# A change to a kernel

A Trainium2 kernel in Tile. Each change is traced through the code before it is run; then its result is given, and at the end why.

## The inputs

From the reference program:

~~~python
D_MODEL = 1024
BATCH = 1
SEQ = 256
DEPTH = 1
LA_HEADS = 4
LA_DK = 128
LA_DV = 128
LA_QK = LA_HEADS * LA_DK
LA_V = LA_HEADS * LA_DV
CONV_K = 4
CHUNK = 64
DIFF_HEADS = 4
DIFF_DH = 64
DIFF_DV = 2 * DIFF_DH
DIFF_QK = DIFF_HEADS * 2 * DIFF_DH
DIFF_V = DIFF_HEADS * DIFF_DV
Q_BLOCK = 128
NUM_BUCKETS = 32
MAX_DISTANCE = 128
D_MIX = LA_V + DIFF_V
SPLIT_SIZES = [3 * LA_QK if False else 2 * LA_QK + LA_V, LA_V, LA_HEADS, LA_HEADS, DIFF_QK, DIFF_QK, DIFF_V]
SPLIT_IDX = [int(s) for s in np.cumsum(SPLIT_SIZES)[:-1]]
IN_DIM = int(sum(SPLIT_SIZES))
LA_CONV_DIM = 2 * LA_QK + LA_V
D_FF = -(-(8 * D_MODEL // 3) // 256) * 256
NORM_EPS = 1e-6
GLA_HEADS = 4
GLA_DK = 64
GLA_DV = 128
GLA_LOWRANK = 16
GLA_TAU = 16.0
GLA_CHUNK = 64
MOBA_HEADS = 8
MOBA_DH = 64
MOBA_BLOCK = 256
MOBA_TOPK = 3
MOBA_QCHUNK = 128
REL_BUCKETS = 32
REL_MAX_DIST = 128
MEM_LEN = 256
MEM_HEADS = 4
MEM_DH = 128
N_GROUPS = 4
EXPERTS_PER_GROUP = 8
N_EXPERTS = N_GROUPS * EXPERTS_PER_GROUP
def setup_inputs(seed=0):
    out = dict(first_inputs(seed))
    for name, value in second_inputs(seed + 1).items():
        if name != "x":
            out[name + "_2"] = value
    return out
def setup_inputs(seed=0):
    import zlib
    import numpy as np
    out = dict(_drawn_inputs(seed))
    spreads = {}
    factors = {'lambda_q2': 2.771,
     'lambda_k2': 6.929,
     'g_mem_2': 7.671,
     'g_mix_2': 2.674,
     'g_gla_head_2': 3.499,
     'g_cross_2': 6.492,
     'b_router_group_2': 21.424,
     'b_router_expert_2': 57.512,
     'g_final_2': 8.049,
     'g_moe_2': 8.0}
    for name, (base, spread) in spreads.items():
        noise = np.random.default_rng([zlib.crc32(name.encode()), seed]).standard_normal(out[name].shape)
        drawn = base * np.exp(spread * noise) if base else spread * noise
        out[name] = __import__('jax').numpy.asarray(drawn.astype(out[name].dtype))
    for name, factor in factors.items():
        out[name] = (out[name] * factor).astype(out[name].dtype)
    return out
~~~

## The kernel

This version passes the check below. Parts that the changes do not touch are left out, as marked.

~~~python
import math
from contextlib import ExitStack
import numpy as np
import concourse.bass as bass
import concourse.tile as tile
from concourse import mybir
import concourse._compat as _compat
def _quiet(msg, *args, **kwargs):
    pass
_compat.warn_once_per_call_stack = _quiet
_compat.log.warn_once_per_call_stack = _quiet
F32 = mybir.dt.float32
# ... lines 13 to 19 left out
T, D = 256, 1024
NEG = -1.0e30
DFF = 2816
NE, DE = 32, 512
# ... lines 24 to 47 left out
    same = (s // 64) == (c // 64)
# ... lines 49 to 65 left out
    bk = t5_buckets()
    oh = np.zeros((33, 384), np.float32)
    for n in range(384):
        rel = min(n - 127, 255)
        oh[bk[rel] if rel >= 0 else 32, n] = 1.0 if rel >= 0 else NEG
    return oh
def colmajor(v):
    v = np.asarray(v)
    return v.reshape(-1, 128).T
def pack_small(I):
    g = lambda n: np.asarray(I[n])
    P = Pack()
    P.add("attn_norm", colmajor(g("attn_norm_w")[0]))
    P.add("ffn_norm", colmajor(g("ffn_norm_w")[0]))
    P.add("g_mix", colmajor(g("g_mix_2")[0]))
    P.add("g_cross", colmajor(g("g_cross_2")[0]))
    P.add("g_moe", colmajor(g("g_moe_2")[0]))
    P.add("g_mem", colmajor(g("g_mem_2")))
    P.add("conv", g("conv_w")[0].reshape(4, 12, 128).transpose(2, 1, 0))
    P.add("la_norm", g("la_norm_w")[0].reshape(128, 1))
    P.add("diff_norm", g("diff_norm_w")[0].reshape(128, 1))
    P.add("gla_norm", g("g_gla_head_2")[0].T)
    P.add("lam_q", np.stack([g("lambda_q1")[0], g("lambda_q2")[0]], 1))
    P.add("lam_k", np.stack([g("lambda_k1")[0], g("lambda_k2")[0]], 1))
    P.add("a_log", np.broadcast_to(g("a_log")[0], (128, 4)))
    P.add("dt_bias", np.broadcast_to(g("dt_bias")[0], (128, 4)))
    ba = np.zeros((1024, 8), np.float32)
    ba[:] = g("w_in")[0][:, 2048:2056]
    P.add("w_ba", ba.reshape(8, 128, 8).transpose(1, 0, 2))
    P.add("w_alr", g("w_in_2")[0][:, 1536:1552].reshape(8, 128, 16).transpose(1, 0, 2))
    P.add("w_alpha", np.concatenate([g("w_alpha_up_2")[0], g("b_alpha_2")[0][None]], 0))
    rb = np.concatenate([g("rel_bias"), g("rel_bias_2")], 1)
    P.add("rel_bias", np.concatenate([rb, np.ones((1, 12), np.float32)], 0))
    wr = np.concatenate([g("w_router_group_2")[0], g("w_router_expert_2")[0]], 1)
    P.add("w_rt", wr.reshape(8, 128, 36).transpose(1, 0, 2))
    P.add("b_rt", np.broadcast_to(np.concatenate([g("b_router_group_2")[0], g("b_router_expert_2")[0]]), (128, 36)))
    P.add("final_norm", colmajor(g("final_norm_w")))
    return P
RD = D ** -0.5
MEM = ((0, 1), (2,), (3,))
ORDER = ("k", "q", "v", "z", "dq", "dk", "dv")
TABLE = {AF.Exp: 0, AF.Ln: 1, AF.Silu: 2, AF.Sigmoid: 3}
TICK = 3413.0
WARM = 0.0
NS1 = 178
NWARM = 18
NKEEP = 5
NAFT = 1
NC1 = 128 + CAP
# ... lines 115 to 124 stand in the diff
           ("vector", "gpsimd"): 155, ("scalar", "gpsimd"): 170, ("gpsimd", "gpsimd"): 95}
    def __init__(self):
        self.free = dict.fromkeys(("tensor", "vector", "scalar", "gpsimd", "sync"), 0.0)
        self.dma, self.step = 0.0, 0.0
        self.tick, self.full, self.cols, self.recent = 0, False, 0.0, []
        self.table = None
        self.wr, self.rd = {}, {}
    def cost(self, eng, op, out, ins):
        n = 1
        for s in out.shape[1:]:
            n *= s
        if eng == "tensor":
            if op == "transpose":
                return max(56, 0.85 * n)
            m = ins[0].shape[-1]
            if ins[0].dtype == F32R:
                return max(109, 0.4225 * n)
            if m == 64:
                return max(80, n) if ins[0].shape[0] == 64 else max(110, 0.95 * n)
            return max(110 if m < 64 else 214, 1.68 * n)
        if n == 1 or op == "tensor_reduce":
            n = 1
            for s in ins[0].shape[1:] if ins else ():
                n *= s
        if eng == "scalar":
            return 0.714 * n + 150
        if eng == "vector":
            return n / 0.96 + (130 if any(i.space == PSUM for i in ins) else 65)
        return 0.84 * n + 36 if op == "memset" else 2.1 * n + 150
    def clock(self, t, c, n):
        k = int((t + c) / TICK)
        if k > self.tick:
            self.full = k == self.tick + 1 and self.cols >= 3300
            self.tick, self.cols = k, 0.0
        self.cols += n
        self.recent = [(a, b) for a, b in self.recent if a > t - TICK] + [(t, n)]
        return c if self.full else 2 * c
    def warm(self):
        t = self.free["tensor"]
        return sum(b for a, b in self.recent if a > t - TICK) >= WARM
    def at(self, ap, eng):
        t, e = self.wr.get(ap.tensor.name, (0.0, eng))
        return t + self.LAT.get((e, eng), 60 if e != eng else 0)
    def note(self, eng, op, args, kw):
        isap = lambda v: hasattr(v, "tensor") and hasattr(v, "ap")
        out = args[0]
        ins = [a for a in (*args[1:], *kw.values()) if isap(a)]
        t = self.free[eng]
        if op == "activation" and args[2] in TABLE and TABLE[args[2]] != self.table:
# ... lines 174 to 223 left out
class Stream:
    def __init__(self, K, plan):
# ... lines 226 to 235 left out
        self.after = lambda: None
        self.raw = [K.raw.tile([128, 2048], F32, name=f"wr{i}") for i in range(RAW)]
        self.hl = [[K.hl.tile([128, 1024], F32R, name=f"w{c}{i}") for c in "hl"] for i in range(HLB)]
    def load(self, upto=RAW):
        while self.loaded < len(self.units) and self.loaded < self.freed + upto:
            src, k, n = self.units[self.loaded]
            w = self.raw[self.loaded % RAW].rearrange("p (k n) -> p k n", n=n)
# ... lines 243 to 248 left out
    def split(self):
        name, u, k0, kk, n, last = self.pieces[self.nsplit]
        hi, lo = self.hl[self.nsplit % HLB]
        self.K.split(self.raw[u % RAW][:, k0 * n:(k0 + kk) * n], hi, lo)
# ... lines 253 to 256 left out
    def pump(self):
        m = self.K.m
        now = m.free["tensor"]
        while self.nsplit < min(self.used + HLB - 1, len(self.pieces)):
            u = self.pieces[self.nsplit][1]
            if u >= self.loaded or m.wr[self.raw[u % RAW].tensor.name][0] > max(now, m.free["vector"]):
# ... lines 263 to 266 left out
    def when(self):
        m = self.K.m
        i = self.used
        if i < self.nsplit:
            return m.at(self.hl[i % HLB][1], "tensor")
        u = self.pieces[i][1]
        return max(m.wr[self.raw[u % RAW].tensor.name][0] if u < self.loaded else 0.0, m.free["vector"]) + 2300
    def next(self, name):
# ... lines 275 to 279 left out
        _, _, _, kk, n, _ = self.pieces[i]
        hi, lo = (w.rearrange("p (k n) -> p k n", n=n) for w in self.hl[i % HLB])
        return hi, lo, kk
class Experts:
    def __init__(self, K, pool):
        self.K, self.slots, self.units, self.n, self.early = K, [], {}, 0, True
# ... lines 286 to 290 left out
        self.more(pool, range(NRE))
# ... lines 292 to 294 left out
    def fetch(self, slot, e, q, cut=False):
        nc, I = self.K.nc, self.K.I
# ... lines 297 to 309 left out
    def load(self, upto):
# ... lines 311 to 314 left out
        if self.n == len(self.order) - 2 and upto >= len(self.order):
# ... lines 316 to 319 left out
            for i, (w, _) in enumerate(two):
# ... lines 321 to 324 left out
class Trans:
    def __init__(self, K, pool, n, name, now=True):
        self.pool, self.n, self.name, self.h = pool, n, name, None
        self.half, self.scale, self.r, self.rb = [], [], None, None
        if now:
            self.make()
    def make(self):
        if self.h is None:
            self.h, self.l = ([self.pool.tile([128, 2, T], F32R, name=self.name + c, tag="g") for _ in range(self.n // 2)]
                              for c in "hl")
    def need(self, k):
        if self.half and k % 4 == 0:
            yield self.half[k // 4]
    def rbc(self, n=2):
        return self.rb[:, None, :].to_broadcast([128, n, T])
    def hi(self, k):
        return self.h[k // 2][:, k % 2]
    def lo(self, k):
        return self.l[k // 2][:, k % 2]
class K:
    def __init__(self, tc, nc, I, out, coff, soff, taps=None):
        self.tc, self.I, self.out = tc, I, out
# ... lines 347 to 387 left out
        while not all(c.done for c in until):
# ... lines 389 to 402 left out
    def take(self, n=1):
        while len(self.freeb) < n:
            yield (n,)
        b = [self.freeb.pop(0) for _ in range(n)]
# ... lines 407 to 469 left out
        for half in range(2):
            if half:
                for d in second:
                    yield d
            for n in range(2):
                k = 4 * half
                while k < 4 * half + 4:
                    yield self.S.when()
                    hi, lo, kk = self.S.next(name)
                    for t in range(2):
                        for k1 in range(kk):
                            self.rows(ps[n][t], x, k + k1, t, hi[:, k1], lo[:, k1], k + k1 == 0, k + k1 == 7)
                            yield 0
                        if k + kk == 8:
                            self.residual(ps[n][t], t, n, ss)
                    k += kk
                if half:
                    self.give(*ps[n])
                    self.finish(done[n])
    def finish(self, c):
        c.done, c.ready = True, self.m.step
    def residual(self, ps, t, n, ss):
        nc = self.nc
        xs = self.x[t][:, n * 512:(n + 1) * 512]
        nc.vector.tensor_tensor(xs, ps, xs, op=ALU.add)
        nc.scalar.activation(self.junk, xs, AF.Square, scale=RD, accum_out=ss[:, t, n:n + 1])
    def to_sb(self, x, dst, scale=1.0):
        nc = self.nc
        def f(i, b):
            o = dst[i]
            if len(b.shape) == 2:
                if len(o.shape) == 3:
                    o = o.rearrange("p a b -> p (a b)")
                nc.scalar.activation(o, b, AF.Copy, scale=x.r[:, i:i + 1])
            elif scale == 1.0:
                nc.vector.tensor_tensor(o, b, x.rbc(), op=ALU.mult)
            else:
                nc.vector.scalar_tensor_tensor(o, b, scale, x.rbc(), op0=ALU.mult, op1=ALU.mult)
        return f
    def rsqrt(self, out, in_, scale, eps):
        nc = self.nc
        nc.vector.tensor_scalar(out, in_, scale, eps, op0=ALU.mult, op1=ALU.add)
        nc.gpsimd.tensor_tensor(out, out, self.mhalf[:, :out.shape[1]], op=ALU.pow)
    def split(self, src, hi, lo):
        self.nc.scalar.activation(hi, src, AF.Copy)
        self.nc.vector.tensor_tensor(lo, src, hi.bitcast(F32), op=ALU.subtract)
    def const(self, name):
        o, n = self.coff[name]
        return self.cst[0][:, o:o + n] if o < NC1 else self.cst[1][:, o - NC1:o - NC1 + n]
    def small(self, name):
        o, n = self.soff[name]
        return self.sml[0][:, o:o + n] if o < NS1 else self.sml[1][:, o - NS1:o - NS1 + n]
    def row_bc(self, v, name):
        w = [self.g1([128, 512], name) for _ in range(2)]
        for n in range(2):
            self.nc.gpsimd.dma_start(w[n], bass.AP(tensor=v.tensor, offset=v.offset + n * 512, ap=[[0, 128], [1, 512]]))
        return w
    def g1(self, shape, name, dt=F32):
        return self.G1.tile(shape, dt, name=name, tag="g")
    def g2(self, shape, name, dt=F32):
        return self.G2.tile(shape, dt, name=name, tag="g")
    def sums(self):
        return self.sm.tile([128, 2, 2], F32, name="nss", tag="nss", bufs=8)
    def squares(self, x, ss, bank):
        nc = self.nc
        for n in range(2):
            for t in range(2):
                xs = x[t][:, n * 512:(n + 1) * 512]
                if t == 0 or n:
                    nc.scalar.activation(self.junk, xs, AF.Square, scale=RD, accum_out=ss[:, t, n:n + 1])
                else:
                    nc.vector.scalar_tensor_tensor(bank, xs, 1.0 / D, xs, op0=ALU.mult, op1=ALU.mult,
                                                   accum_out=ss[:, t, n:n + 1])
    def inv_rms(self, ss, t=slice(0, 2)):
        r = self.sm.tile([128, 2], F32, name="nr", tag="nr", bufs=8)[:, t]
        self.nc.vector.scalar_tensor_tensor(r, ss[:, t, 0], 1e-6, ss[:, t, 1], op0=ALU.add, op1=ALU.add)
        self.nc.gpsimd.tensor_tensor(r, r, self.mhalf[:, t], op=ALU.pow)
        return r
    def norm_chains(self, x, g, out, done, scale):
        out.half = [Chain(self.norm_half(x, n, g, out, done[n])) for n in range(2)]
        out.scale = [Chain(self.spread(out, scale))]
        return [scale, *out.half, *out.scale]
    def norm_half(self, x, n, g, out, after):
        nc = self.nc
        yield after
        out.make()
        for k in (4 * n, 4 * n + 2):
            bank = yield from self.take()
            b = bank.rearrange("p (k n) -> p k n", k=2)
            for kk in range(2):
                for t in range(2):
                    nc.tensor.transpose(b[:, kk, t * 128:(t + 1) * 128], x[t][:, (k + kk) * 128:(k + kk + 1) * 128], self.ident)
            yield
            self.gained(b, g, out, k)
            self.give(bank)
            yield 0
    def gained(self, b, g, out, k):
        gk = [g[:, k + kk:k + kk + 1] for kk in range(2)]
        for kk in range(2):
            self.nc.scalar.activation(out.hi(k + kk), b[:, kk], AF.Copy, scale=gk[kk])
        for kk in range(2):
            self.nc.vector.scalar_tensor_tensor(out.lo(k + kk), b[:, kk], gk[kk], out.hi(k + kk).bitcast(F32),
                                                op0=ALU.mult, op1=ALU.subtract)
    def rms(self, ss, out, after):
        for d in after:
            yield d
        out.r = self.inv_rms(ss)
        yield out.r
    def spread(self, out, scale):
        yield scale
        b = yield from self.take()
        for t in range(2):
            self.mm(b[:, t * 128:(t + 1) * 128], out.r[:, t:t + 1].to_broadcast([128, 128]), self.ident, True, True)
        rb = self.g1([128, T], "rb")
        yield
        self.nc.scalar.activation(rb, b[:, :T], AF.Copy)
        self.give(b)
        out.rb = rb
    def log1pexp(self, out, x, t1, t2, t3):
        nc = self.nc
        nc.vector.scalar_tensor_tensor(t1, x, -1.0, x, op0=ALU.mult, op1=ALU.min)
        yield t1
        nc.scalar.activation(t2, t1, AF.Exp)
        yield t2
        nc.vector.tensor_scalar(t1, t2, 1.0, None, op0=ALU.add)
        nc.vector.scalar_tensor_tensor(t2, t1, 1.0, t2, op0=ALU.subtract, op1=ALU.subtract)
        yield t1
        nc.scalar.activation(out, t1, AF.Ln)
        nc.scalar.activation(t3, out, AF.Exp, scale=-1.0)
        yield t3
        nc.vector.tensor_tensor(t2, t2, t3, op=ALU.mult)
        nc.vector.tensor_tensor(out, out, t2, op=ALU.subtract)
    def plan(self):
        I = self.I
        w1, w2 = I["w_in"][0], I["w_in_2"][0]
        wo, wo2, wco = I["w_out"][0], I["w_out_2"][0], I["w_co_2"][0]
        wgu, wd = I["w_gate_up"][0], I["w_down"][0]
        wkv, pg, pm = I["w_ckv_2"][0], I["w_proj_gla_2"][0], I["w_proj_moba_2"][0]
        cols = lambda w, c0, nk=8: [(w[k * 128:(k + 4) * 128, c0:c0 + 512], 4, 512) for k in range(0, nk, 4)]
        rows = lambda w, k0, k1: [(w[k * 128:(k + 2) * 128, :], 2, 1024) for k in range(k0, k1, 2)]
        outp = lambda w: [(w[h * 512:h * 512 + 512, n * 512:(n + 1) * 512], 4, 512) for h in range(2) for n in range(2)]
        mem = lambda i: [("mem", [(wkv[:, j * 256:(j + 1) * 256], 8, 256)]) for j in MEM[i]]
        start = dict(k=512, q=0, v=1024, z=1536, dq=2056, dk=2568, dv=3080)
        p = [*((n, cols(w1, start[n])) for n in ORDER),
             *mem(0), ("o1", outp(wo)), *mem(1)]
        nf = DFF // 256
        down = lambda f: ("f", [(wd[f * 256:(f + 1) * 256, :], 2, 1024)])
        for f in range(nf):
            p.append(("f", [(wgu[:, c:c + 256], 8, 256) for c in (f * 256, DFF + f * 256)]))
            if f:
                p.append(down(f - 1))
        p += [down(nf - 1), *mem(2), ("gqk", cols(w2, 0)), ("gv", cols(w2, 512)), ("gr", cols(w2, 1024)),
              ("qm", cols(w2, 1552)), ("km", cols(w2, 2064)), ("vm", cols(w2, 2576))]
        for h in range(2):
            p += [("zg", cols(w2, 3088 + h * 512)), ("zm", cols(w2, 4112 + h * 512))]
        for h in range(2):
            p += [("pg", cols(pg, h * 512, 4)), ("pm", cols(pm, h * 512, 4))]
        wcq = I["w_cq_2"][0]
        p += [("o2", outp(wo2))] + [("cq", [(wcq[:, c:c + 256], 8, 256)]) for c in (0, 256)] + [("o3", rows(wco, 0, 4))]
        return p
    def build(self):
        tc = self.tc
        with ExitStack() as top:
            P = lambda name, bufs, **kw: top.enter_context(tc.tile_pool(name=name, bufs=bufs, **kw))
            self.c = P("cst", 1)
            psum = P("psum", 1, space=PSUM)
            self.dram = P("dram", 1, space=DRAM)
            self.sm = P("sm", 2)
            top.enter_context(tc.manual_schedule())
            self.banks = [psum.tile([128, 512], F32, name=f"bank{i}") for i in range(8)]
            self.freeb, self.turn = list(self.banks), 0
# ... lines 641 to 646 stand in the diff
            self.raw = Q("raw", 1)
            with tc.tile_pool(name="g2a", bufs=NG2A, side="right") as self.G2:
                self.begin()
                self.block1_attn()
            self.experts = Experts(self, P("early", 1, side="right", reuse_waits="tile"))
            with tc.tile_pool(name="g2", bufs=NG2, side="right", reuse_waits="tile") as self.G2:
                self.S.after = lambda: self.experts.load(min(self.experts.n + NAFT, NRE))
                self.block1_ffn()
                out = self.mixer()
            self.rt = P("rt", 1, side="right", reuse_waits="tile")
            self.experts.more(P("rawt", 1, side="right", reuse_waits="tile"), range(NRT))
            self.S.after = lambda: self.experts.load(self.experts.n + NAFT)
            self.S.after()
            self.drive(self.norm_, [out])
            self.mem_attn()
            prj.close()
            A = P("moe", 1, side="left", reuse_waits="tile")
# ... lines 664 to 670 stand in the diff
        nc, I = self.nc, self.I
        self.mhalf = self.c.tile([128, 8], F32, name="mhalf")
        nc.gpsimd.memset(self.mhalf, -0.5)
        self.ones = self.c2.tile([128, 128], F32, name="ones")
        nc.gpsimd.memset(self.ones, 1.0)
        self.x = x = [self.c.tile([128, D], F32, name=f"x{t}") for t in range(2)]
        for t, q in enumerate((nc.sync, nc.scalar)):
            q.dma_start(x[t], I["x"][0, t * 128:(t + 1) * 128, :])
        self.cst = [self.c.tile([128, NC1], F32, name="cst1"),
                    self.c2.tile([128, I["consts"].shape[1] - NC1], F32, name="cst2")]
        self.sml = [self.c2.tile([128, NS1], F32, name="sml1"),
                    self.c2.tile([128, I["small"].shape[1] - NS1], F32, name="sml2")]
        nc.sync.dma_start(self.cst[0], I["consts"][:, :NC1])
        nc.sync.dma_start(self.sml[0], I["small"][:, :NS1])
        self.junk = self.c2.tile([128, 512], F32, name="junk")
        self.cut = self.c2.tile([128, 232], F32, name="cut")
        self.S = Stream(self, self.plan())
        self.S.load(2)
        nc.sync.dma_start(self.sml[1], I["small"][:, NS1:])
        nc.sync.dma_start(self.cst[1], I["consts"][:, NC1:])
        self.S.load()
        self.ident = self.const("ident")
        for _ in range(NWARM):
            self.mm(self.banks[0][:, :128], self.ones, self.ones, True, True)
    def bias_strip(self, after):
        nc = self.nc
        oh = self.g2([33, 384], "oneh")
        nc.sync.dma_start(oh, self.I["onehot"])
        yield after
        b = yield from self.take()
        self.mm(b[:12, :384], self.small("rel_bias")[:33], oh, True, True)
        s = self.g2([12, 384], "bts")
        nc.scalar.activation(s, b[:12, :384], AF.Copy)
        self.give(b)
        self.btd = self.dram.tile([12, 384], F32, name="btd", tag="btd")
        nc.gpsimd.dma_start(self.btd, s)
    def load_bias(self, h0):
        dst = self.g2([128, 2, 256], "btab")
        a = self.btd[h0:h0 + 2, :]
        self.nc.gpsimd.dma_start(dst, bass.AP(tensor=a.tensor, offset=a.offset, ap=[[1, 128], [384, 2], [1, 256]]))
        return dst
    def scores(self, s, q, k):
        self.mm(s[:, 0:128], q[:, 0:128], k[:, 128:256], True, True)
        self.mm(s[:, 128:384], q[:, 128:256], k, True, True)
    def softmax(self, s, bias):
        nc = self.nc
        parts = ((0, 128), (128, 384))
        zs, nms = [], []
        for s_, b in zip(s, bias):
            nm = self.sm.tile([128, 2], F32, name="smm", tag="smm", bufs=8)
            z = self.g2([128, 384], "smz")
# ... lines 722 to 724 left out
            zs.append(z)
            nms.append(nm)
        out = []
        for z, nm in zip(zs, nms):
            rs = self.sm.tile([128, 2], F32, name="sme", tag="sme", bufs=8)
            p = self.g2([128, 384], "smp")
# ... lines 731 to 736 left out
    def probs_T(self, p):
# ... lines 738 to 741 left out
        pT = self.g2([128, 3, 128], "pT")
# ... lines 743 to 774 left out
            nc.scalar.activation(hi, src, AF.Copy, scale=sc)
        for hi, lo, src, sc in part:
            nc.vector.scalar_tensor_tensor(lo, src, sc, hi.bitcast(F32), op0=ALU.mult, op1=ALU.subtract)
        self.give(bank)
    def conv_silu(self, raw, which):
        nc = self.nc
        conv = self.small("conv").rearrange("p (c i) -> p c i", i=4)
        ys = {}
        for h in range(5):
            if h < 4:
                src = raw[h // 2][:, h % 2]
                cw = conv[:, which * 4 + h]
                y = ys[h] = self.cv.tile([128, T], F32, name="cy", tag="cy")
                nc.scalar.activation(y, src, AF.Copy, scale=cw[:, 3:4])
                for i in range(3):
                    d = 3 - i
                    nc.vector.scalar_tensor_tensor(y[:, d:], src[:, :T - d], cw[:, i:i + 1], y[:, d:],
                                                   op0=ALU.mult, op1=ALU.add)
            if h == 0:
                continue
            yield ys[h - 1]
            yv = ys[h - 1].rearrange("p (t n) -> p t n", t=2)
            if which == 2:
                nc.scalar.activation(self.vT[(h - 1) // 2][:, (h - 1) % 2], yv, AF.Silu)
                continue
            dst = self.kq[h - 1][:, :, 1 - which]
            nc.scalar.activation(dst, yv, AF.Silu)
            sq = self.cv.tile([128, 2, 128], F32, name="lsq", tag="lsq", bufs=2)
            nc.gpsimd.tensor_tensor(sq, dst, dst, op=ALU.mult)
            self.sqs.append((which, h - 1, sq))
            if h % 2 == 0:
                yield sq
                self.sumsq()
    def sumsq(self):
        while self.sqs:
            which, h, sq = self.sqs.pop(0)
            for t in range(2):
                col = (which * 2 + t) * 4 + h
                self.mm(self.ssp[:, col:col + 1], sq[:, t], self.ones[:, 0:1], True, True)
    def block1_attn(self):
        with self.tc.tile_pool(name="cv", bufs=2, side="right") as self.cv:
            self.block1_attn_()
        for t in range(2):
            self.tap(f"xa{t}", self.x[t])
    def block1_attn_(self):
        nc = self.nc
        ss = self.sums()
        xT = Trans(self, self.XT, 8, "xT")
        self.squares(self.x, ss, self.banks[7])
        n0 = self.norm_chains(self.x, self.small("attn_norm"), xT, [self.m.wr[self.x[1].tensor.name][0]] * 2,
# ... lines 825 to 832 stand in the diff
            v=lambda: self.job_ws("v", xT, 8, self.to_sb(xT, vr)),
            z=lambda: self.job_as("z", xT, 8, lambda t, b: nc.scalar.activation(
                zs[t].rearrange("p h n -> p (h n)"), b, AF.Silu, scale=xT.r[:, t:t + 1])),
            dq=lambda: self.job_ws("dq", xT, 8, self.to_sb(xT, qd, 0.125)),
            dk=lambda: self.job_ws("dk", xT, 8, self.to_sb(xT, [x[:, :, ::-1] for x in kd])),
# ... lines 838 to 844 stand in the diff
            heads.append(Chain(self.diff_head(h, qd, kd, vd, jdk, jdv, cat, heads[h - 2:h - 1])))
        self.memT = Trans(self, self.G1, 8, "memT")
        mem = Chain(self.mem_norm(jz))
        strip = Chain(self.bias_strip(jk))
        self.ss = self.sums()
        self.mk = [self.g1([128, 2, T], "mk") for _ in range(2)]
        self.mv = [self.g1([128, 4, 128], "mv") for _ in range(2)]
        self.mem_jobs(0, mem)
        done = self.marks()
        jo = self.job(self.job_out("o1", cat, self.ss, [delta], heads, done))
        self.mem_jobs(1, mem)
        self.next_norm("ffn_norm", done)
        self.drive([*n0, delta, strip, *heads, mem, *self.norm_], [jo, mem])
    def marks(self):
        return [Chain(None) for _ in range(2)]
    def next_norm(self, g, done):
        xT = self.xT = Trans(self, self.XT, 8, "xT", False)
        self.norm_ = self.norm_chains(self.x, self.small(g), xT, done, Chain(self.rms(self.ss, xT, done)))
    def mem_jobs(self, i, *deps):
        for j in MEM[i]:
            self.job(self.job_half(j, *deps))
    def job_half(self, j, *deps):
        for d in deps:
            yield d
        n, x = j % 2, self.memT
        b = yield from self.take()
        for k0 in range(0, 8, 4):
            yield self.S.when()
            hi, lo, kk = self.S.next("mem")
            for k1 in range(4):
                k = k0 + k1
                for c in range(2):
                    o = b[:, c * 256:(c + 1) * 256]
                    cs = slice(c * 128, (c + 1) * 128)
                    if j < 2:
                        self.mm(o, hi[:, k1, cs], x.hi(k), k == 0 and c == 0, False)
                        self.mm(o, hi[:, k1, cs], x.lo(k), False, False)
                        self.mm(o, lo[:, k1, cs], x.hi(k), False, k == 7)
                    else:
                        self.rows(o, x, k, c, hi[:, k1], lo[:, k1], k == 0 and c == 0, k == 7)
                    yield 0
        if j < 2:
            self.nc.scalar.activation(self.mk[n], b.rearrange("p (c n) -> p c n", c=2), AF.Copy)
        else:
            for t in range(2):
                self.nc.scalar.activation(self.mv[t][:, 2 * n:2 * n + 2], b[:, t * 256:(t + 1) * 256].rearrange("p (h n) -> p h n", h=2), AF.Copy)
        self.give(b)
    def mem_norm(self, after):
        nc = self.nc
        yield after
        m = [[self.g2([128, 512], "memx") for _ in range(2)] for _ in range(2)]
# ... lines 896 to 921 left out
    def delta(self, xT, kr, qr, vr, zs, jk, jq, jv, jz, cat):
# ... lines 923 to 929 left out
        for k in range(8):
            yield from xT.need(k)
            self.mm(b[:8, :T], wba[:, 0, k], xT.hi(k), k == 0, False)
            self.mm(b[:8, :T], wba[:, 0, k], xT.lo(k), False, False)
            self.mm(b[:8, :T], wba[:, 1, k], xT.hi(k), False, k == 7)
        baT = self.g2([8, T], "baT")
        V.tensor_tensor(baT, b[:8, :T], xT.rb[:8], op=ALU.mult)
# ... lines 937 to 957 left out
        trg = self.g2([128, 8, 64], "trg")
# ... lines 959 to 972 left out
        ET = self.g2([128, 8, 64], "ET")
        egq = [self.g2([128, 8, 64], "egq") for _ in RR]
# ... lines 975 to 987 left out
        self.kq = kq = [self.g2([128, 2, 2, 128], "kq") for _ in range(4)]
        self.vT = [self.g2([128, 2, 2, 128], "vT") for _ in range(2)]
# ... lines 990 to 997 left out
        for t in range(2):
# ... lines 999 to 1003 left out
            k_ = self.g2([128, 4, 2, 64], "KE")
# ... lines 1005 to 1020 left out
        kb, kd, av = [None] * 2, [None] * 2, [None] * 2
        MM = [None] * 2
        def masked(l):
            mks = self.g2([128, 2, 4, 64], "mk")
# ... lines 1025 to 1029 left out
        for l in range(6):
            pts = []
            for t in range(2):
# ... lines 1033 to 1038 left out
                pt = self.g2([128, 4, 64], "ipt")
# ... lines 1040 to 1046 left out
            for t in range(2):
# ... lines 1048 to 1051 left out
                m2 = self.g2([128, 2, 4, 64], "im")
# ... lines 1053 to 1072 left out
            if l == 0:
                yield 0
                for t in range(2):
# ... lines 1076 to 1080 left out
                    kb[t], kd[t] = self.g2([128, 4, 128], "kb"), self.g2([128, 4, 128], "kd")
                    V.tensor_tensor(kb[t], b, hb(BB, t, 128), op=ALU.mult)
                    for h in range(4):
                        nc.scalar.activation(kd[t][:, h], b[:, h], AF.Copy, scale=st[:, EKD, t * 4 + h:t * 4 + h + 1])
                    self.give(bank)
            if l == 1:
                qs = [self.g2([128, 4, 2, 64], "qs") for _ in range(2)]
# ... lines 1088 to 1100 left out
        for t in range(2):
# ... lines 1102 to 1106 left out
            av[t] = self.g2([128, 4, 128], "av")
# ... lines 1108 to 1111 left out
        for t in range(2):
# ... lines 1113 to 1118 left out
            wT.append(self.g2([128, 4, 128], "wT"))
# ... lines 1120 to 1129 left out
            u.append(self.g2([128, 4, 128], "u"))
# ... lines 1131 to 1134 left out
        for t in range(2):
            vn = self.g2([128, 4, 128], "vn")
            ob = yield from self.take()
            O = ob.rearrange("p (h n) -> p h n", h=4)
            for j in range(2):
# ... lines 1140 to 1155 left out
                if not (t == 1 and j == 1):
                    bank = yield from self.take()
                    SP = bank.rearrange("p (h n) -> p h n", h=4)
                    for h in range(4):
                        self.mm(SP[:, h], kd[t][R, h], vsrc[R, h], True, True)
                    S2 = self.g2([128, 4, 128], "S")
# ... lines 1162 to 1175 left out
            y = self.g2([128, 4, 128], "lay")
            for h in range(4):
                V.scalar_tensor_tensor(y[:, h], O[:, h], f[:, h:h + 1], zs[t][:, h], op0=ALU.mult, op1=ALU.mult)
# ... lines 1179 to 1181 left out
            else:
                yield 0
                yield from self.to_T(y0, cat, 0, 0, self.small("la_norm"))
                yield y
                yield from self.to_T(y, cat, 0, 1, self.small("la_norm"))
# ... lines 1187 to 1200 left out
    def diff_head(self, h, qd, kd, vd, jdk, jdv, cat, after):
# ... lines 1202 to 1212 left out
        for m in range(2):
            R = RR[m]
            self.scores(s[m], qd[h // 2][R, h % 2], kd[h // 2][R, h % 2])
# ... lines 1216 to 1223 left out
        p = self.g2([128, 384], "dp")
# ... lines 1225 to 1234 left out
        self.mm(pv[:, 0], pT[:, 0], vd[0][:, h], True, True)
        self.mm(pv[:, 1], pT[:, 1], vd[0][:, h], True, False)
        self.mm(pv[:, 1], pT[:, 2], vd[1][:, h], False, True)
        f = yield from self.inv_norm(pv, 2, 1e-5)
        y = self.g2([128, 2, 128], "dy")
# ... lines 1240 to 1246 left out
        b, hi = bank[:, :T], cat.hi(4 + h)
        nc.scalar.activation(hi, b, AF.Copy, scale=self.dn)
        V.scalar_tensor_tensor(cat.lo(4 + h), b, self.dn, hi.bitcast(F32), op0=ALU.mult, op1=ALU.subtract)
        self.give(bank)
    def block1_ffn(self):
        nc, I = self.nc, self.I
# ... lines 1253 to 1256 left out
        x2 = self.xT = Trans(self, self.XT, 8, "xT", False)
# ... lines 1258 to 1261 left out
    def job_ffn(self, xT, ss, done):
# ... lines 1263 to 1265 left out
        def gate_up(f):
# ... lines 1267 to 1285 left out
            ht = Trans(self, self.G2, 2, "fh")
            for c in range(2):
                w = self.g2([128, 2, T], "fgu")
# ... lines 1289 to 1308 left out
                    if f == nf - 1:
                        self.residual(acc[n][t], t, n, ss)
                if f == nf - 1:
                    self.give(*acc[n])
                    self.finish(done[n])
        prev = None
        for f in range(nf):
            ht = yield from gate_up(f)
            if prev is not None:
                yield from down(f - 1, prev)
            prev = ht
        for b in gub:
            self.give(*b)
        yield from down(nf - 1, prev)
    def final_norm(self, ss, out, done):
        nc, I = self.nc, self.I
        V = nc.vector
        gb = self.row_bc(I["final_norm_w"], "gb")
        for d in done:
            yield d
        r = self.inv_rms(ss)
        yield r
        for h in out.half:
            yield h
        ss2 = self.sums()
        for n in range(2):
            for t in range(2):
                xs = self.x[t][:, n * 512:(n + 1) * 512]
                V.scalar_tensor_tensor(xs, xs, r[:, t:t + 1], gb[n], op0=ALU.mult, op1=ALU.mult)
                nc.scalar.activation(self.junk, xs, AF.Square, scale=RD, accum_out=ss2[:, t, n:n + 1])
            yield 0
        r2 = self.inv_rms(ss2)
        yield r2
        V.tensor_tensor(r2, r2, r, op=ALU.mult)
        out.r = r2
        yield r2
    def mixer(self):
        nc, I = self.nc, self.I
        xT, n2 = self.xT, self.norm_
        V = nc.vector
        G = lambda n, shp=(4, 128): self.g2([128] + list(shp), n)
        F = lambda ap: ap.rearrange("p a b -> p (a b)")
        qk, vg, rg, vm = [[G(n) for _ in range(2)] for n in ("gqk", "vg", "rg", "vm")]
        qm, km = [[G("qkm", (2, T)) for _ in range(2)] for _ in range(2)]
        jqk = self.job(self.job_ws("gqk", xT, 8, lambda i, b: V.tensor_tensor(
            qk[i].rearrange("p (c a) n -> p c (a n)", c=2), b, xT.rbc(), op=ALU.mult)))
        jgv = self.job(self.job_as("gv", xT, 8, self.to_sb(xT, vg)))
        jgr = self.job(self.job_as("gr", xT, 8, lambda t, b: nc.scalar.activation(
            F(rg[t]), b, AF.Silu, scale=xT.r[:, t:t + 1])))
# ... lines 1358 to 1364 stand in the diff
                V.tensor_tensor(sg[2 * z + i], b, xT.rbc(), op=ALU.mult)
                nc.scalar.activation(sg[2 * z + i], sg[2 * z + i], AF.Sigmoid)
            jz.append(self.job(self.job_ws(n, xT, 8, sigm)))
        og, om = Trans(self, self.G2, 4, "og"), Trans(self, self.G2, 4, "om")
        gla = Chain(self.gla(xT, qk, vg, rg, jqk, jgv, jgr, og))
# ... lines 1370 to 1376 stand in the diff
                s_ = sg[half * 4 + i]
                V.tensor_tensor(s_, b, s_, op=ALU.mult)
            def merged(i, b, half=half):
                s0, s1 = sg[half * 4 + i], sg[half * 4 + 2 + i]
                V.tensor_tensor(s1, b, s1, op=ALU.mult)
                V.tensor_tensor(s1, s0, s1, op=ALU.add)
                self.split(s1, mg.h[half * 2 + i], mg.l[half * 2 + i])
            self.job(self.job_ws("pg", og, 4, gated, gla))
            halves.append(self.job(self.job_ws("pm", om, 4, merged, *pairs)))
        self.ss = self.sums()
        done = self.marks()
        jo = self.job(self.job_out("o2", mg, self.ss, halves[:1], halves[1:], done))
        self.drive([*n2, gla, *pairs], halves)
        self.next_norm("g_cross", done)
        return jo
    def gla(self, xT, qk, vg, rg, jqk, jgv, jgr, og):
        nc = self.nc
        V = nc.vector
        RR = [slice(0, 64), slice(64, 128)]
        G = lambda n, shp=(4, 128): self.g2([128] + list(shp), n)
        F = lambda ap: ap.rearrange("p a b -> p (a b)")
        wa = self.g2([128, 2, 128], "walr", F32R)
        self.split(self.small("w_alr"), wa[:, 0], wa[:, 1])
        wa = wa.rearrange("p s (k n) -> p s k n", n=16)
        alr = self.g2([32, T], "alr")
        nc.gpsimd.memset(alr, 1.0)
        yield xT.half[1]
        yield xT.scale[0]
        b = yield from self.take()
        for k in range(8):
            self.mm(b[:16, :T], wa[:, 0, k], xT.hi(k), k == 0, False)
            self.mm(b[:16, :T], wa[:, 0, k], xT.lo(k), False, False)
            self.mm(b[:16, :T], wa[:, 1, k], xT.hi(k), False, k == 7)
        yield
        V.tensor_tensor(alr[:16], b[:16, :T], xT.rb[:16], op=ALU.mult)
        yield
        for t in range(2):
            self.mm(b[:, t * 256:(t + 1) * 256], alr[:17, t * 128:(t + 1) * 128], self.small("w_alpha")[:17], True, True)
        z, la, t1, t2, t3 = (G(n, (512,)) for n in ("gz", "gla", "gt1", "gt2", "gt3"))
        yield
        V.tensor_copy(z, b)
        self.give(b)
        yield from self.log1pexp(la, z, t1, t2, t3)
        V.scalar_tensor_tensor(la, z, 0.0, la, op0=ALU.min, op1=ALU.subtract)
        V.tensor_scalar(la, la, 1.0 / 16.0, None, op0=ALU.mult)
        z = t1 = t2 = t3 = None
        yield
        bp = yield from self.take()
        for blk in range(2):
# ... lines 1426 to 1443 left out
        qs, ki, qe, kd = G("gqs"), G("gki"), G("gqe"), G("gkd")
        V.scalar_tensor_tensor(F(qs), F(qk[0]), 0.125, F(e1), op0=ALU.mult, op1=ALU.mult)
        V.tensor_tensor(F(ki), F(qk[1]), F(e2), op=ALU.mult)
        V.tensor_tensor(F(kd), F(qk[1]), F(e4), op=ALU.mult)
# ... lines 1448 to 1465 left out
        for i in range(4):
            nc.tensor.transpose(b[:, i], kd[:, i], self.ident)
# ... lines 1468 to 1471 left out
        qs = ki = kd = None
# ... lines 1473 to 1475 left out
        for n in range(3):
# ... lines 1477 to 1483 left out
            s_ = [G("gS", (2, 128)) for _ in range(2)]
# ... lines 1485 to 1524 left out
    def moba_pair(self, blk, qm, km, vm, jkm, jvm, om, after):
# ... lines 1526 to 1563 left out
        self.split(bank[:, :T], om.hi(blk), om.lo(blk))
        self.give(bank)
    def mem_attn(self):
        nc = self.nc
        xT, n3 = self.xT, self.norm_
        q = [self.g1([128, 2, T], "cq") for _ in range(2)]
        jq = [self.job(self.job_cq(xT, q[i])) for i in range(2)]
        co = Trans(self, self.G1, 4, "co")
# ... lines 1572 to 1600 left out
    def job_o3(self, co, heads, ss, done):
        taken = yield from self.take(4)
        ps = [taken[:2], taken[2:]]
        for k in (0, 1, (2, 3)):
# ... lines 1605 to 1610 left out
            for n in range(2):
                for t in range(2):
                    for (hi, lo, _), k in zip(w, ks):
# ... lines 1614 to 1620 left out
    def router(self, done, ss):
# ... lines 1622 to 1627 left out
        hT = [self.g1([128, 2, T], "hT") for _ in range(4)]
# ... lines 1629 to 1652 left out
        for _ in range(NKEEP):
# ... lines 1654 to 1691 left out
        def best_experts():
            m1, o1 = yield from first_max(el, 8, 8, e8)
# ... lines 1694 to 1700 left out
            return m1, o1, m2, o2, a8
# ... lines 1702 to 1710 left out
        (m1, o1, m2, o2, a8), (go, pg) = res
# ... lines 1712 to 1731 left out
        V.tensor_tensor(tt, m2, m1, op=ALU.subtract)
# ... lines 1733 to 1766 left out
    def mem_head(self, h, q, jq, co, after):
# ... lines 1768 to 1782 left out
        p = self.g1([128, 2, T], "cp")
# ... lines 1784 to 1797 left out
        pT = self.g1([128, 2, T], "cpT")
# ... lines 1799 to 1801 left out
        for m in range(2):
            self.mm(bank[:, :T], self.mv[m][:, h], pT[:, m], m == 0, m == 1)
        yield
        self.split(bank[:, :T], co.hi(h), co.lo(h))
        self.give(bank)
    def moe(self, A):
        tc, nc, I = self.tc, self.nc, self.I
# ... lines 1809 to 1827 left out
        def weights_T(n, pw, pwT=None):
# ... lines 1829 to 1831 left out
            if pwT is None:
                pwT = self.rt.tile([128, T], F32, name="pwT", tag="pwT")
            V.tensor_copy(pwT[:n * CAP], b[:n * CAP, :T])
            return pwT
        def gate_up(n, xe, ws):
            g = [self.bank() for _ in range(2)]
# ... lines 1838 to 1841 left out
            sg = A.tile([128, DE], F32, name="sg", tag="sg")
            R = slice(0, n * CAP)
            nc.scalar.activation(sg[R], g[0][R], AF.Silu)
            V.tensor_tensor(sg[R], g[1][R], sg[R], op=ALU.mult)
            return sg
# ... lines 1847 to 1884 left out
        def square(c, t):
            junk = A.tile([128, 512], F32, name="junk", tag="sg")
# ... lines 1887 to 1909 left out
        most = nc.values_load(self.most[0:1, 0:1], min_val=0, max_val=T)
# ... lines 1911 to 1934 left out
        pwb = weights_T(2, oh, more[:, 512:512 + T])
# ... lines 1936 to 1941 left out
        with tc.If(most > CAP):
            with tc.For_i(0, NE, 1) as e:
# ... lines 1944 to 1949 left out
                for _ in range(1, T // CAP):
# ... lines 1951 to 1972 left out
def kernel(**inputs):
# ... lines 1974 to 1979 left out
    out = nc.dram_tensor("out_0_dram", (1, T, D), F32, kind="ExternalOutput").ap()
# ... lines 1981 to 1984 left out
~~~

## The check

Each version is built for the chip and then run in the instruction-level simulator with its race detector on. The run must end, and the outputs must be finite and agree with the reference within bounds. A version can fail by a data race, a semaphore race, a deadlock, NaN or inf, wrong values, a read of memory that it has not written, or a refusal by the build. The simulator fills memory that was never written with NaN and refuses most reads of bytes that still belong to an earlier tile. Tile gives a tile its slot at its first write; tiles of one tag take their slots in the order in which the code first writes them, while other ready work may be reordered; a deadlock over slots is found when the kernel is built.

## Change 1, to the kernel above

~~~diff
--- before.py
+++ after.py
@@ -115,10 +115,11 @@
 RAW = 3
 HLB = 4
 NXT = 8
-NG1 = 20
-NG2A = 22
-NG2 = 17
-NRL, NRT, NRE = 14, 4, 5
+NM1 = 8
+NG1 = 12
+NG2A = 34
+NG2 = 13
+NRL, NRT, NRE = 14, 3, 6
 class Pace:
     LAT = {("tensor", "vector"): 200, ("tensor", "scalar"): 200, ("vector", "tensor"): 205, ("scalar", "tensor"): 225,
            ("gpsimd", "tensor"): 300, ("scalar", "vector"): 142, ("vector", "scalar"): 128, ("vector", "vector"): 127,
@@ -641,6 +642,7 @@
             prj = ExitStack()
             Q = lambda name, bufs: prj.enter_context(tc.tile_pool(name=name, bufs=bufs, side="left"))
             self.c2 = Q("cst2", 1)
+            self.M1 = Q("m1", NM1)
             self.G1 = Q("g1", NG1)
             self.XT = Q("xt", NXT)
             self.hl = Q("hl", 1)
@@ -664,7 +666,7 @@
             raw = lambda i: 11 + (len(self.S.units) - i) % RAW
             hl = lambda i: 7 + (len(self.S.pieces) - i) % HLB
             self.experts.more(P("rawl", 1, side="left", reuse_waits="tile"),
-                              [raw(3), raw(2), 6, 5, raw(1), hl(4), hl(3), 2, hl(2), 0, 4, hl(1), 1, 3])
+                              [0, 1, raw(3), raw(2), 6, 5, raw(1), hl(4), hl(3), 2, hl(2), 4, hl(1), 3])
             self.experts.early = False
             self.moe(A)
     def begin(self):
@@ -825,8 +827,8 @@
                               Chain(self.rms(ss, xT, [])))
         pair = lambda n, f: [f([128, 2, T], n) for _ in range(2)]
         kr, qr, vr = pair("kr", self.g2), pair("qr", self.g2), pair("vr", self.g2)
-        qd, kd = pair("dqk", self.g1), pair("dqk", self.g1)
-        zs, vd = [[self.g1([128, 4, 128], n) for _ in range(2)] for n in ("zs", "vd")]
+        qd, kd = pair("dqk", self.g2), pair("dqk", self.g2)
+        zs, vd = [[self.g2([128, 4, 128], n) for _ in range(2)] for n in ("zs", "vd")]
         jobs = dict(
             k=lambda: self.job_ws("k", xT, 8, self.to_sb(xT, kr)),
             q=lambda: self.job_ws("q", xT, 8, self.to_sb(xT, qr)),
@@ -838,7 +840,7 @@
             dv=lambda: self.job_as("dv", xT, 8, self.to_sb(xT, vd)))
         jobs = {n: self.job(jobs[n]()) for n in ORDER}
         jk, jq, jv, jz, jdk, jdv = (jobs[n] for n in ("k", "q", "v", "z", "dk", "dv"))
-        cat = Trans(self, self.G1, 8, "cat")
+        cat = Trans(self, self.M1, 8, "cat")
         delta = Chain(self.delta(xT, kr, qr, vr, zs, jk, jq, jv, jz, cat))
         heads = []
         for h in range(4):
@@ -1358,7 +1360,7 @@
         jqm = self.job(self.job_ws("qm", xT, 8, self.to_sb(xT, qm, 0.125)))
         jkm = self.job(self.job_ws("km", xT, 8, self.to_sb(xT, [x[:, :, ::-1] for x in km])))
         jvm = self.job(self.job_as("vm", xT, 8, self.to_sb(xT, vm)))
-        sg = [self.g1([128, 2, T], "msg") for _ in range(8)]
+        sg = [(self.g1 if i < 6 else self.g2)([128, 2, T], "msg") for i in range(8)]
         jz = []
         for z, n in enumerate(("zg", "zm", "zg", "zm")):
             def sigm(i, b, z=z):
@@ -1370,7 +1372,7 @@
         pairs = []
         for b in range(4):
             pairs.append(Chain(self.moba_pair(b, qm, km, vm, jkm, jvm, om, pairs[b - 2:b - 1])))
-        mg = Trans(self, self.G1, 8, "mg")
+        mg = Trans(self, self.M1, 8, "mg")
         halves = []
         for half in range(2):
             def gated(i, b, half=half):
~~~

### Trace

1. The diff, hunk by hunk.
- Constants: `NM1 = 8` is new; `NG1` 20→12, `NG2A` 22→34, `NG2` 17→13; `NRT` 4→3, `NRE` 5→6, `NRL` stays 14.
- `build`: new left-side pool `m1` with 8 bufs, opened between `cst2` and `g1`, closed by `prj.close()`.
- `build`: the list passed to `experts.more` for pool `rawl` is reordered.
- `block1_attn_`: `qd`, `kd`, `zs`, `vd` (8 tiles) move from `G1` to `g2a`, tag "g".
- `cat` (8 tiles) moves from `G1` to `M1`.
- `mixer`: `sg[6]`, `sg[7]` move from `G1` to `g2`.
- `mg` (8 tiles) moves from `G1` to `M1`.

2. Slot size and the left side. The largest tag "g" tiles are `[128, 2, T]`, `[128, 4, 128]` and `[128, 512]`, each 512 four-byte values, so 2 KiB per partition. Left side before: `g1` 20 × 2 = 40 KiB. After: `m1` 16 + `g1` 24 = 40 KiB. `xt`, `hl` and `raw` keep their offsets.

3. Peak in the attention phase. Fixed parts per partition: `raw` 3 × 8192 = 24576 B; `hl` 8 × 4096 = 32768; `xt` 16384; `m1`+`g1` 40960; `x` 8192; `ones` 512; `junk` 2048; `cut` 928; the printed tiles of `cv` 2 × 1024 + 2 × 1024 = 4096; `g2a` 34 × 2048 = 69632. Sum: 200096 B. `small` holds 48 + 48 + 1+1+4+2+2+4+4 + 64 + 128 + 256 + 12 + 288 + 36 + 8 = 906 columns, 3624 B, giving 203720. Does it fit? The Trainium skill, "SBUF — State Buffer", gives about 208 KiB usable, 212992 B. That leaves about 9,000 B for `mhalf`, the constants, pool `sm` and the other tiles of `cv`, most of whose sizes are left out.

4. The later phases bound that unknown. The size of an expert slot is left out (lines 292–294); the index arithmetic `raw = 11 + ...`, `hl = 7 + ...` counts 14 regions over the freed left side: 3 of `raw` (8 KiB each), 4 `hl` pairs (8 KiB each), 2 of `xt`, 5 of the 40 KiB. That fits 8 KiB slots. On that size the FFN/mixer right side was 5 × 8 + 17 × 2 = 74 KiB and becomes 6 × 8 + 13 × 2 = 74 KiB. With the printed tiles of `cv` the attention right side is 68 + 4 = 72 KiB, below a 74 KiB that already fits with the same left side. The tail was 40 + 32 = 72 KiB plus `rt`, now 48 + 24 = 72 KiB. Total expert slots: 14 + 4 + 5 = 23 and 14 + 3 + 6 = 23. No phase grows beyond a fitted one.

5. `M1`. `cat` = `Trans(..., 8)` makes 4 hi and 4 lo tiles, 8 in all, against 8 bufs. `mg` takes 8 more. Can `mg` wait on a `cat` that is never released? The last reader of `cat` is `job_out("o1", cat, ...)`, and `self.drive(..., [jo, mem])` completes it inside `block1_attn_`, before `mixer`. `mg` is written by `self.split(s1, mg.h[...], mg.l[...])` for indices 0..3 and read by `job_out("o2", mg, ...)`; `self.drive(self.norm_, [out])` finishes that before `prj.close()`.

6. `G1` in attention, 12 bufs. Tiles: `rb` of the first norm (1), `memT` (8), `mk` (2), `mv` (2), `rb` of the FFN norm (1), and whatever `mem_norm` adds in lines 896–921, which are left out. The printed total is 14. Order of first writes matters:
- first `rb`: 1 live. Its last printed readers are the projection evacuations up to `dk` and `baT` in `delta`.
- `memT` after `jz`: 9.
- `mem_jobs(0)` runs j = 0, 1 after `dv`, writing `mk[0]`, `mk[1]`: 11, or 10 once `rb` is released.
- `mem_jobs(1)` runs j = 2 after `o1`: `mv[t][:, 0:2]` for both t, so both `mv` tiles: 8 + 4 = 12, with the first `rb` gone.
- FFN `rb`, written by `spread` after `done`: a 13th.

7. Does that 13th tile deadlock? `plan` places `mem(2)` (j = 3) after `down(nf - 1)`, so part of `memT` is read after the FFN. For `j >= 2` the branch calls `self.rows(o, x, k, c, ...)`, whose body is left out. If `rows` reads both `x.hi` and `x.lo`, all 8 `memT` tiles stay live through the FFN with `mk` and `mv`: 12 of 12. `residual` calls `rows` with the full-precision hi/lo scheme, and `Trans` carries both halves, so both are the natural operands. The FFN `rb` is written by `nc.scalar.activation(rb, b[:, :T], AF.Copy)` in `spread`, which `next_norm("ffn_norm", done)` always builds through `norm_chains`.

8. Following it through. `rms` waits for both `done` marks, set at the end of `o1`. `spread` then issues two matmuls and the `rb` write. `job_half(2)` starts after `o1` and writes `mv` only after 8 × 2 groups of `rows`. Either order gives 13 tiles: `memT` 8, `mk` 2, `mv` 2, `rb` 1.
- `rb` first: `mv[0]` takes slot 12 and `mv[1]` waits on a release. `mk` lives to `mem_attn`, `memT` to j = 3. `rb` is released after its last FFN reader. The `mv[1]` copy sits on ScalarE under `manual_schedule`, ahead of the FFN's ScalarE work (`split` of every weight piece). The Trainium skill, "PSUM — Partial Sum Buffer", states that the ScalarE queue is strict FIFO. If the FFN reads `xT.rb`, those reads depend on splits queued behind the blocked copy: a cycle.
- `mv` first: the `rb` write waits on `memT`, whose last reader j = 3 follows all FFN weight pieces, split on ScalarE behind the blocked write: again a cycle.
The one printed escape is an `rb` with no reader, released right after its write, in the order `rb` first. `gate_up` produces `fgu` tiles of shape `[128, 2, T]`, feature-major like the `job_ws` outputs, where the per-token scale needs `rbc()`; those lines (in 1289–1308) are left out.

9. Does step 6 place `memT` correctly? `self.memT = Trans(self, self.G1, 8, "memT")` is unchanged, and `now=True` creates all 8 tiles with tag "g" in `G1`. Each `h[k//2]`, `l[k//2]` is read again at j = 3 for k = 0..7. With 20 bufs the 13 fitted; with 12 they exceed by one.

10. Remaining places. Mixer `G1`: `mk`, `mv` 4, `rb` 1, `sg` 6: 11, once `gb` 2 is released after `final_norm`. Mixer `g2`: `qk`, `vg`, `rg`, `vm`, `qm`, `km` are 12 tiles, `gla` holds five of `gz..gt3` plus `walr`, `alr`, and `sg[6:8]` are added, against 13 instead of 17; a second slot risk. `g2a` gains 8 tiles and 12 slots. The `rawl` list remains a permutation of 0..13, under `reuse_waits="tile"`.

11. Weighing. Space closes in step 4, `M1` in step 5, and operands are unchanged. The printed lifetimes put 13 tiles in a 12-slot tag across the FFN, and both write orders in step 8 end in a cycle unless the FFN `rb` goes unread; the `g2` pool adds a second chance of the same fault. The forecast is a slot deadlock found at build.

Verdict before the run: it deadlocks (chance of passing: 30 in 100).

### Result

The version deadlocked.

~~~text
DeadlockException: Deadlock detected!
Tile rb_2246 (needed by I-2255, InstActivation from kernel.py::213) is waiting for a slot of tag 'g' of pool 'g1' (bufs=12); all of that tag's slots are held by gb_2183, gb_2184, memTh_186, memTh_187, memTh_188, memTh_189, memTl_190, memTl_191, memTl_192, memTl_193, mk_195, mk_196.
If the tiles on a line above must be live at the same time, raise bufs= for their tag or give some of them another tag.
  line 1983, in kernel: with tile.TileContext(nc) as tc:
~~~

## Trying a fix

Steps 6 to 8 found this: `rb_2246` is the tile they count as one too many for `g1` (bufs=12). The message lists `memTh` 4, `memTl` 4, `mk` 2 and, unlike step 8, `gb` 2; both `mv` would follow, 15 in all. `NG1 = 12` set it off. `M1` idles between `cat` and `mg`, so `rb` and `gb` belong there.

~~~diff
--- before.py
+++ after.py
@@ -522,5 +522,5 @@
         return self.sml[0][:, o:o + n] if o < NS1 else self.sml[1][:, o - NS1:o - NS1 + n]
     def row_bc(self, v, name):
-        w = [self.g1([128, 512], name) for _ in range(2)]
+        w = [self.M1.tile([128, 512], F32, name=name, tag="g") for _ in range(2)]
         for n in range(2):
             self.nc.gpsimd.dma_start(w[n], bass.AP(tensor=v.tensor, offset=v.offset + n * 512, ap=[[0, 128], [1, 512]]))
@@ -582,5 +582,5 @@
         for t in range(2):
             self.mm(b[:, t * 128:(t + 1) * 128], out.r[:, t:t + 1].to_broadcast([128, 128]), self.ident, True, True)
-        rb = self.g1([128, T], "rb")
+        rb = self.M1.tile([128, T], F32, name="rb", tag="g")
         yield
         self.nc.scalar.activation(rb, b[:, :T], AF.Copy)
~~~

`G1` then holds `memT` 8, `mk` 2 and `mv` 2, exactly 12, and later 4 plus 6 `msg`. In `M1`, the first `rb` is read before the diff heads write the last `cat` tiles, `gb` follows the `cat` readers, and the mixer's `rb` is read before `mg`. No space is added. The main risk is a second fault that this one hid: `g2` with 13 slots in the mixer. Left-out users of `g1` are another. Chance of passing: 50 in 100.

The patched version passed the check.

The run confirms that `g1` with 12 slots suffices once `rb` and `gb` leave it, and that `NG2 = 13` builds; the patched version was not run on a chip. The patch cures the fault and keeps every size of the change. It gives up some freedom: `gb` and later `rb` tiles now share the 8 `M1` slots and can wait on `cat` or `mg`. The two hunks were tested only together.

## Why change 1 failed

The message gives the deciding rule: tiles of one tag that are live together need that many bufs. `gb` counts from the `gpsimd.dma_start` in `row_bc`, issued at the top of `final_norm` ahead of `for d in done`, though its readers follow the FFN. The 20 slots of `g1` protected these same lines before.

On a chip. The build stops while the instructions are being ordered, so no program exists and nothing reaches a chip.

The trace in hindsight. Right pool and waiting tile, partly wrong holders. Steps 6 to 8 decided it: `memT` lives to j = 3 and `rb` finds no slot.

- Step 8: "Either order gives 13 tiles: `memT` 8, `mk` 2, `mv` 2, `rb` 1" is false. The message shows `gb` 2 and no `mv`. For the same reason step 8's case in which `mv[1]` waits is false: `rb` itself waits, with neither `mv` tile written yet. The escape that steps 8 and 11 leave open, an `rb` that goes unread, is no escape either: with `gb` holding two slots, `rb` never gets a slot for its write.
- Step 6: "The printed total is 14" leaves out the two `gb` tiles, which `row_bc` takes from `g1` in a printed line.
- Step 7: "`residual` calls `rows`" is false. `residual` holds only an add and a `Square`; the `rows` call stands in the loop that also calls `residual`.
- Step 9: "exceed by one" is false. With `gb` the set is 8 + 2 + 2 + 2 + 1 = 15, three over. Step 11 repeats the false count of 13.

Steps 4, 7 and 8 rested on left-out lines. All 8 `memT` tiles are confirmed live. Step 10's `g2` risk and the space doubt are settled for the check: the patched version keeps `NG2 = 13` and every pool size.

To carry over. When a change lowers `bufs` of a shared tag, count every tile of that tag from its first write to its last read at the busiest point. Include loads such as `row_bc` that a chain issues ahead of its first `yield`, since they take slots long before their readers run.
